# A change to a kernel

A Trainium2 kernel in Tile. Each change is traced through the code before it is run; then its result is given, and at the end why.

## The inputs

From the reference program:

~~~python
D_MODEL = 2048
BATCH = 1
SEQ = 512
DEPTH = 1
PLE_DIM = 256
ATT_HEADS = 16
ATT_HD = 64
ATT_W = ATT_HEADS * ATT_HD
ROT_DIM = ATT_HD // 4
ROPE_THETA = 500000.0
DILATION_CFG = ((128, 1), (512, 4), (2048, 16))
HG_HEADS = 8
HG_DK = 128
HG_DV = 128
HG_W = HG_HEADS * HG_DV
HG_F = HG_HEADS * HG_DK
HG_CHUNK = 64
MIX_W = ATT_W + HG_W
SPLITS = (ATT_W, ATT_W, ATT_W, ATT_W,
          HG_F, HG_F, HG_F, HG_W, HG_W)
IN_W = sum(SPLITS)
SPLIT_IDX = [int(i) for i in np.cumsum(SPLITS)[:-1]]
EPS = 1e-6
NEG = -1e30
DEPTH_2 = 2
HEAD_DIM = 128
RET_HEADS = 6
RET_W = RET_HEADS * HEAD_DIM
RET_CHUNK = 128
DIFF_HEADS = 4
DIFF_QK = HEAD_DIM // 2
DIFF_W = DIFF_HEADS * HEAD_DIM
Q_BLOCK = 128
LRU_W = 768
LRU_BLOCKS = 8
LRU_BW = LRU_W // LRU_BLOCKS
CONV_W = 4
LRU_C = 8.0
D_MIX = RET_W + DIFF_W + LRU_W
SPLIT_SIZES = (RET_W, RET_W, RET_W, RET_W,
               DIFF_W, DIFF_W, DIFF_W, DIFF_W,
               LRU_W, LRU_W)
D_IN = sum(SPLIT_SIZES)
def setup_inputs(seed=0):
    out = dict(first_inputs(seed))
    for name, value in second_inputs(seed + 1).items():
        if name != "x":
            out[name + "_2"] = value
    return out
def setup_inputs(seed=0):
    import zlib
    import numpy as np
    out = dict(_drawn_inputs(seed))
    spreads = {}
    factors = {'lb_fwd': 8.0,
     'lb_bwd': 8.0,
     'diff_lambda_k1_2': 2.853,
     'diff_subln_g_2': 3.597,
     'lru_ba_2': 64.0,
     'lru_bx_2': 63.673,
     'lru_conv_b_2': 3.939}
    for name, (base, spread) in spreads.items():
        noise = np.random.default_rng([zlib.crc32(name.encode()), seed]).standard_normal(out[name].shape)
        drawn = base * np.exp(spread * noise) if base else spread * noise
        out[name] = __import__('jax').numpy.asarray(drawn.astype(out[name].dtype))
    for name, factor in factors.items():
        out[name] = (out[name] * factor).astype(out[name].dtype)
    return out
~~~

## The kernel

This version passes the check below. Parts that the changes do not touch are left out, as marked.

~~~python
import math
from contextlib import ExitStack
import numpy as np
import concourse.bass as bass
import concourse.tile as tile
from concourse import mybir
F32 = mybir.dt.float32
F32R = mybir.dt.float32r
I32 = mybir.dt.int32
U8 = mybir.dt.uint8
AF = mybir.ActivationFunctionType
ALU = mybir.AluOpType
PSUM = bass.MemoryType.PSUM
P = 128
T = 512
D = 2048
KT = D // P
EPS = 1e-6
NEG = -1e30
PI = math.pi
ATT_HD = 64
DILATION_CFG = ((128, 1), (512, 4), (2048, 16))
# ... lines 23 to 25 left out
LB = 96
COLS = [("g_pre", 16), ("pre_norm_g_2", 32), ("diff_subln_g_2", 2), ("g_hg", 1), ("lb_fwd", 16), ("lb_bwd", 16), ("lru_conv_w_2", 48),
        ("lru_conv_b_2", 12)]
COLS_LB = [("lru_ba_2", 16), ("lru_bx_2", 16), ("lru_lambda_2", 16)]
HOMES = (("kf", 1, 1), ("kb", 1, 1), ("w1", 1, 2), ("w2", 1, 2), ("zz", 3, 2), ("zz", 3, 2), ("zz", 3, 2), ("att", 1, 4))
# ... lines 31 to 48 left out
    rot = (pp % 64) < 16
# ... lines 50 to 65 left out
KC = ["ident", "cols"]
class Net:
    def __init__(self, ctx, tc, A, out):
# ... lines 69 to 71 left out
        pool = lambda name, bufs=1, **k: ctx.enter_context(tc.tile_pool(name=name, bufs=bufs, **k))
# ... lines 73 to 78 left out
        self.tab_dram = nc.dram_tensor("tables", [4, P, T], F32, kind="Internal").ap()
        self.xs_dram = nc.dram_tensor("x_stream", [T, D], F32, kind="Internal").ap()
        self.pieces, self.rb, self.last_in = 0, None, None
        self.queue, self.credit, self.spacing, self.vts = [], 0.0, 3.0, {}
        self.col = {}
        K = self.K = {}
        self.ones = self.cp.tile([P, P], F32, name="ones")
        nc.vector.memset(self.ones, 1.0)
        self.param_columns()
        for n in KC:
            a = A["kc_" + n]
            t = self.cp.tile(list(a.shape), F32, name="kc_" + n)
# ... lines 91 to 93 left out
        with tc.high_priority(offset=3 * BIG):
            nc.scalar.activation(self.cp.tile([P, 1], F32, name="act0"), self.ones[:, 0:1], AF.Copy)
# ... lines 96 to 98 left out
        self.ones_r = self.cp.tile([P, P], F32R, name="ones_r")
        nc.vector.tensor_copy(self.ones_r, self.ones)
        self.eps = K["cols"][:, 6:7]
        self.mhalf = self.cp.tile([P, 4], F32, name="mhalf")
        nc.vector.memset(self.mhalf, -0.5)
    def add(self, gen):
        self.queue.append(gen)
    def unit(self):
        while self.queue:
            try:
                next(self.queue[0])
                return True
            except StopIteration:
                self.queue.pop(0)
        return False
    def tick(self, us):
        self.credit += us
        while self.queue and self.credit >= self.spacing:
            self.credit -= self.spacing
            self.unit()
        if not self.queue:
            self.credit = 0.0
    def drain(self):
        while self.unit():
            pass
        self.credit = 0.0
    def const(self, pool, n):
        a = self.A["kc_" + n]
        t = pool.tile(list(a.shape), F32, name="kc_" + n)
        self.nc.scalar.dma_start(t, a)
        self.K[n] = t
    def hp(self):
        return self.tc.high_priority(offset=BIG)
    def bank(self, tag="m", name="mb"):
        if tag == "o":
            return self.mixp.tile([P, T], F32, tag="o", name=name, bufs=1)
        return self.mixp.tile([P, T], F32, tag="m", name=name)
    def in_order(self, on, f):
        if not on:
            return f()
        with ExitStack() as st:
            if self.last_in:
                st.enter_context(self.tc.issue_after(self.last_in.ins))
            self.last_in = f()
        return self.last_in
    def in_turn(self, last, f, n=4):
        for b in range(n):
            with self.tc.issue_after(last.ins):
                last = f(b)
        return last
    def param_columns(self):
        for nm, cols, w in (("pc", COLS, P), ("pl", COLS_LB, LB)):
            n = sum(c for _, c in cols)
            t = self.cp.tile([w, n], F32, name=nm)
            (self.nc.scalar if nm == "pc" else self.nc.gpsimd).dma_start(t, self.A["kc_" + nm])
            at = 0
            for name, c in cols:
                self.col[name] = t[:, at:at + c]
                at += c
    def trig(self, pool, pos, invc, signc, C, S, tag, nb):
        nc, K = self.nc, self.K
        V = nc.vector
        MAGIC = 1.5 * 2.0 ** 23
# ... lines 162 to 164 left out
        ang = pool.tile([P, T], F32, tag=tag, name="ang", bufs=nb)
        kf = pool.tile([P, T], F32, tag=tag, name="kf", bufs=nb)
# ... lines 167 to 177 left out
    def tables(self, pool, tag, nb):
        pos = self.positions(pool, "positions_2", tag, nb, tag)
        for i, (ci, si) in enumerate(((2, 3), (4, 5))):
            C, S = (pool.tile([P, T], F32, tag=tag, name="tab", bufs=nb) for _ in range(2))
            self.trig(pool, pos, ci, si, C, S, tag, nb)
            for j, t in enumerate((C, S)):
                self.nc.gpsimd.dma_start(self.tab_dram[2 * i + j], t)
    def positions(self, pool, name, tag, nb, tag2="gt"):
        nc = self.nc
        a = self.A[name]
        pi = pool.tile([P, T], I32, tag=tag, name="pi", bufs=nb)
        nc.gpsimd.dma_start(pi, bass.AP(tensor=a.tensor, offset=a.offset, ap=[[0, P], [1, T]]))
        pf = pool.tile([P, T], F32, tag=tag2, name="pf", bufs=nb if tag2 == tag else 2)
        nc.vector.tensor_copy(pf, pi)
        return pf
    def rstd(self, out, src, n):
        nc = self.nc
        nc.scalar.activation(out, src, AF.Ln, bias=self.eps[:src.shape[0]], scale=1.0 / n)
        nc.scalar.activation(out, out, AF.Exp, scale=-0.5)
    def wpiece(self, wap, k0, nk, cols, cw, keep=None):
# ... lines 198 to 202 left out
        with self.tc.high_priority(offset=2 * BIG):
            raw = self.wp.tile([P, nk, n], F32, tag="raw", name="raw", bufs=2)
            start = self.pieces <= 2
            for r in ([slice(i, i + 1) for i in range(nk)] if start else [slice(0, nk)]):
                for j, c in enumerate(cols):
                    src = wap[(k0 + r.start) * P:(k0 + r.stop) * P, c:c + cw].rearrange("(a p) c -> p a c", p=P)
                    self.in_order(start, lambda: nc.sync.dma_start(raw[:, r, j * cw:(j + 1) * cw], src))
# ... lines 210 to 212 left out
            for i in range(2):
# ... lines 214 to 219 left out
                hi = pool.tile([P, h, n], F32R, name="whi", **dst[0])
                lo = pool.tile([P, h, n], F32R, name="wlo", **dst[1])
# ... lines 222 to 225 left out
    def proj(self, wap, cols, U, cb, kts=range(KT), before=None, half_first=False, first=False):
        nc = self.nc
        cw = 256
        nm = len(cols) * 2
        nk = 4 // len(cols)
        kts = list(kts)
# ... lines 232 to 235 left out
        acc = [self.accp.tile([P, T], F32, tag="acc", name="acc") for _ in range(nm)]
        for i in range(0, len(steps), nk):
            wk = self.wpiece(wap, steps[i][0], nk, cols, cw)
            mk = [(m, k) for k in range(nk) for m in range(nm)]
            if i == 0 and not half_first and not first or i + nk == len(steps):
                mk = [(m, k) for m in range(nm) for k in range(nk)]
            for j, (m, k) in enumerate(mk):
                if before and j % nm == 0:
                    before(i + j // nm)
                kt, tok = steps[i + k]
                uh, ul = (u[:, tok] for u in U[kt])
# ... lines 247 to 251 left out
                nc.tensor.matmul(d, wk[k][1][:, s], uh, start=False, stop=sp, skip_group_check=half_first)
                if j % nm == nm - 1:
                    self.tick(nm * 0.648 * (tok.stop - tok.start) / T)
        with self.hp():
            for m in range(nm):
                cb(m, acc[m])
    def projT(self, wap, c0, U, cb, kts=range(KT), cw=512, before=None):
# ... lines 259 to 262 left out
        acc = [self.accp.tile([P, T], F32, tag="acc", name="acct") for _ in range(4 // n)]
        dst = [acc[t // n][:, (t % n) * cw:(t % n) * cw + cw] for t in range(4)]
        for i in range(0, KT, nk):
            wk = self.wpiece(wap, kts[i], nk, [c0], cw)
            steps = [(k, t) for k in range(nk) for t in range(4)]
            if n > 1 or i in (0, KT - nk):
                steps = [(k, t) for t in range(4) for k in range(nk)]
            for j, (k, t) in enumerate(steps):
                if before and j % 4 == 0:
                    before(i + j // 4)
# ... lines 273 to 287 left out
    def u_tiles(self):
        return [(self.up.tile([P, T], F32R, name=f"uh{k}"), self.up.tile([P, T], F32R, name=f"ul{k}"))
                for k in range(KT)]
    def mx(self, k):
        return self.mxp.tile([P, T], F32, name=f"mx{k}")
    def load_x(self, xp, U):
        nc, A = self.nc, self.A
        V, G, S_ = nc.vector, nc.gpsimd, nc.scalar
        xt = {}
        homes = list(HOMES)
        def load():
            tag, nb, n = homes.pop(0)
            k = len(xt)
            t = xp.tile([P, n, T], F32, tag=tag, name="xt", bufs=nb)
# ... lines 302 to 312 left out
        ssq = self.cp.tile([P, T], F32, name="rb")
# ... lines 314 to 329 left out
        def square(k):
            with self.tc.issue_after(self.whis[-1].ins):
                S_.activation(ssq if k == 0 else xt[k], xt[k], AF.Square)
            if k:
                with self.tc.issue_after(self.wlos[-1].ins):
                    V.tensor_tensor(ssq, ssq, xt[k], op=ALU.add)
        def finish():
            self.rb = ssq
            self.stream_stats()
        self.input_stats, self.input_square = finish, square
        return row
    def stack_q(self, pool, z):
        nc = self.nc
        a = pool.tile([P, T], F32R, tag="qs", name="qa", bufs=4)
        b = pool.tile([P, T], F32R, tag="qs", name="qb", bufs=4)
        lo, up = slice(0, 64), slice(64, P)
        nc.scalar.activation(a[lo], z[lo], AF.Copy)
        nc.vector.tensor_tensor(a[up], z[lo], a[lo].bitcast(F32), op=ALU.subtract)
        nc.scalar.activation(b[up], z[up], AF.Copy)
        nc.vector.tensor_tensor(b[lo], z[up], b[up].bitcast(F32), op=ALU.subtract)
        return a, b
    def stack_k(self, pool, z):
        nc = self.nc
        res = []
        for r, o in ((slice(0, 64), slice(64, P)), (slice(64, P), slice(0, 64))):
            h = pool.tile([P, T], F32R, tag="ks", name="kh", bufs=8)
            l = pool.tile([P, T], F32R, tag="ks", name="kl", bufs=8)
            nc.scalar.activation(h[r], z[r], AF.Copy)
            nc.vector.tensor_tensor(l[r], z[r], h[r].bitcast(F32), op=ALU.subtract)
            nc.gpsimd.dma_start(h[o], h[r])
            nc.gpsimd.dma_start(l[o], l[r])
            res.append((h, l))
        return res
    def att_round(self, pool, r, U):
        nc, A = self.nc, self.A
        V, G, S_ = nc.vector, nc.gpsimd, nc.scalar
        w = A["w_in"][0]
        rot = {}
        def evac(nm):
            def cb(m, acc):
                z = pool.tile([P, T], F32, tag="qk", name=nm, bufs=4)
                S_.activation(z, acc, AF.Copy)
                rot[nm, m] = z
            return cb
        def vcb(t, ps):
            for i, v in enumerate(vts):
                p2 = ps[:, i * P:(i + 1) * P].rearrange("p (h e) -> p h e", e=64)
                S_.activation(v[:, t, :, 0:64], p2, AF.Copy, scale=self.rc[:, t:t + 1])
                V.scalar_tensor_tensor(v[:, t, :, 64:128], p2, self.rc[:, t:t + 1], v[:, t, :, 0:64].bitcast(F32),
                                       op0=ALU.mult, op1=ALU.subtract)
        self.proj(w, [OFF1["aq"] + 256 * r], U, evac("q"))
        self.proj(w, [OFF1["ak"] + 256 * r], U, evac("k"))
        if r % 2 == 0:
            vts = self.vts["a"] = [pool.tile([P, 4, 2, P], F32R, tag="va", name="va", bufs=5) for _ in range(4)]
            self.projT(w, OFF1["av"] + 256 * r, U, vcb)
        return rot, self.vts["a"][2 * (r % 2):2 * (r % 2) + 2]
    def att_mix(self, pool, r, rot, vts, C, S, zsw):
        nc = self.nc
        V, G, S_ = nc.vector, nc.gpsimd, nc.scalar
        stk = {}
        for m in range(2):
            for i, nm in enumerate(("q", "k")):
                z, sw = rot[nm, m], zsw[i]
                for b in (0, 64):
                    S_.dma_start(sw[b:b + 8], z[b + 8:b + 16])
                    S_.dma_start(sw[b + 8:b + 16], z[b:b + 8])
                G.tensor_tensor(sw[0:80], sw[0:80], S[0:80], op=ALU.mult)
                V.tensor_tensor(z, z, C, op=ALU.mult)
                V.tensor_tensor(z[0:80], z[0:80], sw[0:80], op=ALU.add)
                stk[nm, m] = (self.stack_q if nm == "q" else self.stack_k)(pool, z)
        sms, halves, po = {}, {}, {}
        LAG = 2
        for i in range(16 + LAG + 1):
            yield
            if i < 16:
                hd, qt = divmod(i, 4)
                m, sub = divmod(hd, 2)
                q, (kh, kl) = stk["q", m][sub], stk["k", m][sub]
                qs = q[:, qt * P:(qt + 1) * P]
                ps = self.bank()
                nc.tensor.matmul(ps, qs, kh, start=True, stop=False)
                nc.tensor.matmul(ps, qs, kl, start=False, stop=True)
                sm = pool.tile([P, T], F32, tag="sm", name="sm", bufs=4)
                st = pool.tile([P, 4], F32, tag="st", name="st", bufs=6)
# ... lines 414 to 422 left out
            if 0 <= n < 16:
                qi = n % 2
                if qi == 0:
                    halves[n // 2] = (pool.tile([P, 4, 256], F32R, tag="ph", name="ph", bufs=2),
                                      pool.tile([P, 4, 256], F32R, tag="pl", name="pl", bufs=2))
                ph, pl = halves[n // 2]
                sm = sms.pop(n)
                pt = self.bank()
                for j in range(4):
# ... lines 432 to 437 left out
            if n >= 1 and n % 2 == 1:
                hd, hf = divmod(n // 2, 2)
                m, sub = divmod(hd, 2)
                ph, pl = halves.pop(n // 2)
                if hf == 0:
                    po[hd] = self.bank("o", "po")
                dst = po[hd][:, hf * 256:(hf + 1) * 256]
                for j in range(4):
                    vs = vts[hd // 2][:, j, hd % 2, :]
                    nc.tensor.matmul(dst, vs, ph[:, j, :], start=j == 0, stop=False)
                    nc.tensor.matmul(dst, vs, pl[:, j, :], start=False, stop=j == 3)
                if hf == 1:
                    if sub == 0:
                        self.mixed[2 * r + m] = self.mx(2 * r + m)
                    o, p = self.mixed[2 * r + m], po.pop(hd)
                    tmp = pool.tile([64, T], F32, tag="ot", name="ot", bufs=1)
                    S_.activation(tmp, p[64:P], AF.Copy)
                    V.tensor_tensor(o[64 * sub:64 * sub + 64], p[0:64], tmp, op=ALU.add)
    def hg_round(self, pool, r, U, state, first=False, before=None):
        nc, A = self.nc, self.A
        V, G, S_ = nc.vector, nc.gpsimd, nc.scalar
        w = A["w_in"][0]
        qs, fs, fbs = {}, {}, {}
        later = []
        def scaled(acc, t, then):
            if first:
                S_.activation(t, acc, AF.Copy)
                def rest():
                    V.tensor_tensor(t, t, self.rb, op=ALU.mult)
                    then(t)
                if self.rb:
                    rest()
                else:
                    later.append(rest)
            else:
                V.tensor_tensor(t, acc, self.rb, op=ALU.mult)
                then(t)
        def qcb(m, acc):
            q = qs[m] = pool.tile([P, T], F32, tag="hq", name="hq", bufs=4)
            scaled(acc, q, lambda q: S_.activation(q, q, AF.Silu))
        def fcb(store, o):
            def cb(m, acc):
                f = store[m] = pool.tile([P, T], F32, tag=f"hf{o}", name="hf", bufs=4)
                c = o + 2 * r + m
                def then(f):
                    S_.activation(f, f, AF.Sigmoid)
                    if "lb" not in state:
                        with self.tc.issue_after(self.row_done.ins):
                            state["lb"] = self.lower_bounds(pool)
                    lbc, omc = state["lb"]
                    (V if first else G).tensor_scalar(f, f, omc[:, c:c + 1], lbc[:, c:c + 1], op0=ALU.mult, op1=ALU.add)
                scaled(acc, f, then)
            return cb
        def stats(i):
            if first and i in (0, 4, 8):
                for k in range(6 * (i // 4), min(6 * (i // 4) + 6, KT)):
                    self.input_square(k)
            if first and i == 12:
                self.input_stats()
                for f in later:
                    f()
        cq, cf = qcb, fcb(fs, 0)
        def both(m, acc):
            (cq if m < 2 else cf)(m % 2, acc)
        self.proj(w, [OFF1["hq"] + 256 * r, OFF1["hff"] + 256 * r], U, both, before=before, first=first)
        self.proj(w, [OFF1["hfb"] + 256 * r], U, fcb(fbs, 8), before=stats)
        for m in range(2):
            self.add(self.hg_head(pool, 2 * r + m, qs[m], fs[m], fbs[m]))
        if r % 2 == 0:
            self.head_v(pool, "vh", w, OFF1["hv"] + 256 * r, U, 2 * r, 4)
    def head_v(self, pool, tag, wap, c0, U, h0, n, bufs=6):
        vts = []
        for h in range(0, n, 2):
            vts.append(pool.tile([P, 4, 256], F32, tag=tag, name=tag, bufs=bufs // 2))
        def vcb(t, ps):
            for h in range(n if t == 3 else 0):
                self.vts[h0 + h] = vts[h // 2][:, :, h % 2 * P:(h % 2 + 1) * P]
            for h, v in enumerate(vts):
                self.nc.scalar.activation(v[:, t, :], ps[:, h * 256:(h + 1) * 256], AF.Copy, scale=self.rc[:, t:t + 1])
        self.projT(wap, c0, U, vcb, cw=n * P)
    def hg_head(self, pool, h, q, f, fb):
        nc = self.nc
        V, G, S_ = nc.vector, nc.gpsimd, nc.scalar
        for _ in range(0 if h else 4):
            yield
        kb = pool.tile([P, T], F32, tag="kb", name="kb")
        kf = pool.tile([P, T], F32, tag="kf", name="kf")
        S_.activation(kb, fb, AF.Copy, bias=1.0, scale=-1.0)
        S_.activation(kf, f, AF.Copy, bias=1.0, scale=-1.0)
        att = pool.tile([P, 4 * T], F32, tag="att", name="att")
        dgv = att.rearrange("p (a b) -> p a b", a=4)
        diag = bass.AP(tensor=att.tensor, offset=att.offset, ap=[list(att.ap[0]), [T + P, 4], [1, P]])
        kk = pool.tile([P, T], F32, tag="sq", name="kk", bufs=2)
        G.tensor_tensor(kk, kb, kf, op=ALU.add)
        w1 = pool.tile([P, 2, T], F32, tag="w1", name="w1")
        w2 = pool.tile([P, 2, T], F32, tag="w2", name="w2")
# ... lines 534 to 536 left out
        def operands(lv):
            m = 1 << lv
            z = pool.tile([P, 2, T], F32, tag="zz", name="zz", bufs=3)
            if lv == 0:
# ... lines 541 to 544 left out
                t3 = pool.tile([P, 3, 256], F32, tag="t3a", name="t3")
# ... lines 546 to 562 left out
            if lv < 8:
# ... lines 564 to 570 left out
                if lv < 7:
                    tn = pool.tile([P, 3, nb // 2], F32, tag=("t3a", "t3b")[lv % 2], name="t3")
# ... lines 573 to 575 left out
        zs = {0: operands(0)}
        yield
        ps = self.bank()
        for t in range(4):
# ... lines 580 to 582 left out
        for lv in range(9):
            if lv < 8:
                zs[lv + 1] = operands(lv + 1)
            yield
            z = zs.pop(lv)
            qz, kz = z[:, 0], z[:, 1]
            if lv < 7:
# ... lines 590 to 613 left out
        while h not in self.vts:
            yield
        vt = self.vts.pop(h)
        vs = pool.tile([P, 2, 4, P], F32R, tag="w1", name="vs")
        vh, vl = vs[:, 0], vs[:, 1]
# ... lines 619 to 621 left out
        def split(t):
            a = rows[t] = pool.tile([P, 2, T], F32R, tag="zz", name="as", bufs=3)
            S_.activation(a[:, 0], dgv[:, t, :], AF.Copy)
            V.tensor_tensor(a[:, 1], dgv[:, t, :], a[:, 0].bitcast(F32), op=ALU.subtract)
        split(0)
        split(1)
        yield
        po = self.bank("o", "ho")
        for t in range(4):
            if t % 2 == 0:
                yield
            a = rows.pop(t)
            nc.tensor.matmul(po, vh[:, t, :], a[:, 0], start=t == 0, stop=False)
            nc.tensor.matmul(po, vh[:, t, :], a[:, 1], start=False, stop=False)
            nc.tensor.matmul(po, vl[:, t, :], a[:, 0], start=False, stop=t == 3)
            if t < 2:
                split(t + 2)
        yield from self.head_norm(pool, po, 8 + h, self.col["g_hg"][:, 0:1], ("zz", 3, pool))
    def head_norm(self, pool, po, k, g, hl):
        nc = self.nc
        V, S_ = nc.vector, nc.scalar
        sq = pool.tile([P, T], F32, tag="sq", name="sq", bufs=2)
        S_.activation(sq, po, AF.Square)
        tag, bufs, hp = hl
        h2 = hp.tile([P, 2, T], F32R, tag=tag, name="sqs", bufs=bufs) if tag == "zz" else None
        hi, lo = (h2[:, i] if h2 is not None else hp.tile([P, T], F32R, tag=tag, name="sqs", bufs=bufs)
                  for i in range(2))
        S_.activation(hi, sq, AF.Copy)
        V.tensor_tensor(lo, sq, hi.bitcast(F32), op=ALU.subtract)
        yield
        yield
        ps = self.bank()
        nc.tensor.matmul(ps, self.ones_r, hi, start=True, stop=False)
        nc.tensor.matmul(ps, self.ones_r, lo, start=False, stop=True)
        self.rstd(sq, ps, P)
        o = self.mx(k)
        if g is None:
            V.tensor_tensor(o, po, sq, op=ALU.mult)
        else:
            V.scalar_tensor_tensor(o, po, g, sq, op0=ALU.mult, op1=ALU.mult)
        self.mixed[k] = o
    def gates(self, pool, wap, off, n, base, U):
        nc = self.nc
        for g0 in range(0, n, 2):
            def cb(m, acc, g0=g0):
                k = base + g0 + m
                t = pool.tile([P, T], F32, tag="gt", name="gt", bufs=2)
                nc.vector.tensor_tensor(t, acc, self.rb, op=ALU.mult)
                nc.scalar.activation(t, t, AF.Silu)
                while k not in self.mixed:
                    self.unit()
                nc.gpsimd.tensor_tensor(self.mixed[k], self.mixed[k], t, op=ALU.mult)
            self.proj(wap, [off + 128 * g0], U, cb)
    def lower_bounds(self, pool):
        nc = self.nc
        V = nc.vector
        lb = pool.tile([P, 16], F32, name="lb")
        om = pool.tile([P, 16], F32, name="om")
        e = pool.tile([P, 4, 8], F32, name="lbe")
        for i, n in enumerate(("lb_fwd", "lb_bwd")):
            c = self.col[n]
            mxx = e[:, 3]
# ... lines 684 to 692 left out
    def tok_rows(self, pool, wap, gi, U, order, evac, X, fresh, before=None, more=None, at=None, src=None):
        nc = self.nc
        V, S_ = nc.vector, nc.scalar
        a = self.A["kc_gb"]
        yt = [[self.mx(4 * t + i) for i in range(4)] for t in range(4)]
        ss = pool.tile([P, 4, 6], F32, tag="ss", name="ss", bufs=2)
        V.memset(ss, EPS)
        gb = {}
        def gains(c):
            g = gb[c] = pool.tile([P, T], F32, tag="gb", name="gb", bufs=2)
            S_.dma_start(g, bass.AP(tensor=a.tensor, offset=a.offset + gi * D + c, ap=[[0, P], [1, T]]))
        def out(t, c, n, acc):
            b = c // T * T
            o = slice(c - b, c - b + n)
            i = (c + 256) // T
            ins, rest = evac(t, c, n, acc, yt[t][c // T][:, o], gb[b][:, o], ss[:, t, i:i + 1])
            if src is not None and t == 3 and i < 4:
                with self.tc.issue_after(ins.ins):
                    S_.dma_start(X[i], src[i * P:(i + 1) * P, :])
            if c == 1792:
                return rest
            rest()
# ... lines 715 to 728 left out
        for t in range(4):
            acc = self.accp.tile([P, T], F32, tag="acc", name="accl")[:, 0:256]
# ... lines 731 to 738 left out
            with self.tc.high_priority(offset=3 * BIG):
                rest = out(t, 1792, 256, acc)
                r = pool.tile([P, 2], F32, tag="r", name="r", bufs=2)
# ... lines 742 to 747 left out
    def tok_rstd(self, r, tmp, ss):
        self.nc.vector.tensor_reduce(tmp, ss, mybir.AxisListType.X, ALU.add)
        self.nc.gpsimd.tensor_tensor(r, tmp, self.mhalf[:, 0:r.shape[1]], op=ALU.pow)
# ... lines 751 to 769 left out
    def first_half(self, U, X, g, i0=8):
        def at(t, i):
            n = 16 * (t - 2) + i - i0
            if n >= 0 and n % 3 == 0 and n < 24:
                self.new_rows(U, X, 0, g, n // 3 * 2)
        return at
    def keep_stream(self, pool, X):
        self.ss = self.cp.tile([P, 4, 5], F32, name="ssx")
        self.nc.vector.memset(self.ss, EPS)
        for t in range(4):
            for i in range(4):
                sq = pool.tile([P, T], F32, tag="sq", name="sq")
                self.nc.scalar.activation(sq, X[t][:, i * T:(i + 1) * T], AF.Square, scale=D ** -0.5,
                                          accum_out=self.ss[:, t, i:i + 1])
            self.nc.gpsimd.dma_start(self.xs_dram[t * P:(t + 1) * P, :], X[t])
    def token_stats(self):
        nc = self.nc
        r = self.cp.tile([P, 4], F32, name="rct")
        self.rc = self.cp.tile([P, 4], F32, name="rc")
        self.tok_rstd(self.rc, r, self.ss)
        rb = self.rb = self.cp.tile([P, T], F32, name="rb")
        ps = self.bank()
        for t in range(4):
            c = slice(t * P, (t + 1) * P)
            nc.vector.tensor_scalar(rb[:, c], self.ident, self.rc[:, t:t + 1], None, op0=ALU.mult)
            nc.tensor.matmul(ps[:, c], self.ones, rb[:, c], start=True, stop=True)
        nc.scalar.activation(rb, ps, AF.Copy)
    def lru_entry(self, l, U, X):
        g = self.col["pre_norm_g_2"][:, 16 * l:16 * l + 16]
        ks = list(range(NH, KT, 2)) + list(range(0, NH, 2))
        def before(i):
            if i >= 4 and ks:
                self.new_rows(U, X, 1, g, ks.pop(0))
        self.lru_first(l, U, lambda run: run(before=before, half_first=True))
    def split(self, U, k, src, s=slice(0, T), g=None):
        nc = self.nc
        uh, ul = (u[:, s] for u in U[k])
        src = src[:, s]
        if g is None:
            nc.scalar.activation(uh, src, AF.Copy)
            nc.vector.tensor_tensor(ul, src, uh.bitcast(F32), op=ALU.subtract)
        else:
            gc = g[:, k:k + 1]
            nc.scalar.activation(uh, src, AF.Copy, scale=gc)
            nc.vector.scalar_tensor_tensor(ul, src, gc, uh.bitcast(F32), op0=ALU.mult, op1=ALU.subtract)
    def stream_stats(self):
# ... lines 816 to 822 left out
        rc = self.cp.tile([P, 4], F32, name="rc")
# ... lines 824 to 828 left out
    def first_block(self):
        nc, A, tc = self.nc, self.A, self.tc
        U = self.u_tiles()
        self.mixed = {}
        w = A["w_in"][0]
        with tc.tile_pool(name="hg", bufs=1, reuse_waits="tile") as pool:
            K = self.K
            K["masks"] = pool.tile([P, 7 * P], U8, name="masks")
# ... lines 837 to 839 left out
            def before(i):
                if i == 0:
                    row(1)
                row(i + 2)
            state = {}
            self.spacing = 2.66
            self.hg_round(pool, 0, U, state, True, before)
            for r in range(1, 4):
# ... lines 848 to 850 left out
        with tc.tile_pool(name="at", bufs=1, reuse_waits="tile") as pool:
            C = pool.tile([P, T], F32, name="ropec")
            S = pool.tile([P, T], F32, name="ropes")
            zsw = [pool.tile([P, T], F32, name=f"zsw{i}") for i in range(2)]
            self.const(pool, "logc")
            self.trig(pool, self.positions(pool, "positions", "sm", 4), 0, 1, C, S, "sm", 4)
            for t in (C, S):
                nc.gpsimd.tensor_tensor(t, t, self.rb, op=ALU.mult)
            for z in zsw:
                nc.gpsimd.memset(z, 0.0)
            self.spacing = 3.2
            for r in range(4):
                self.add(self.att_mix(pool, r, *self.att_round(pool, r, U), C, S, zsw))
            self.gates(pool, w, OFF1["ag"], 8, 0, U)
            self.drain()
        with tc.tile_pool(name="h1", bufs=1, reuse_waits="tile") as pool:
            X = [pool.tile([P, D], F32, name=f"x{t}") for t in range(4)]
            order = list(range(6)) + list(range(8, 16)) + [6, 7]
            U = self.u_tiles()
            for k in order:
                self.split(U, k, self.mixed[k])
            es = {}
            sq = lambda: pool.tile([P, T], F32, tag="sq", name="sq")
            def gated(t, c, n, acc, y, g, ss):
                ins = nc.scalar.activation(y, acc, AF.Sigmoid)
                nc.vector.tensor_tensor(y, y, es[t, c // T][:, c % T:c % T + n], op=ALU.mult)
                nc.scalar.activation(sq()[:, :n], y, AF.Square, scale=D ** -0.5, accum_out=ss)
                return ins, lambda: nc.vector.tensor_tensor(y, y, g, op=ALU.mult)
            def load(c):
                if c == 512:
                    self.tables(pool, "e", EB)
                elif c == 1024:
                    self.pT = self.load_p(pool)
# ... lines 884 to 887 left out
            for c in (0, 1):
                for _ in self.ple_cols(pool, c, es):
                    n += 1
                    if n >= 4:
                        self.new_rows(U, X, 1, None, ks.pop(0))
            def before(i):
                if ks:
                    self.new_rows(U, X, 1, None, ks.pop(0))
            def more(c):
                self.drain()
                if c in (512, 1024):
                    self.spacing = 6.0
                    self.add(self.ple_cols(pool, c // 512 + 1, es))
            self.tok_rows(pool, A["w_pg"][0], 1, U, range(KT), gated, X, lambda t, i: None, before, more,
# ... lines 902 to 905 left out
    def plain(self, sq):
        def evac(t, c, n, acc, y, g, ss):
            ins = self.nc.scalar.activation(sq()[:, :n], acc, AF.Square, scale=D ** -0.5, accum_out=ss)
            return ins, lambda: self.nc.vector.tensor_tensor(y, acc, g, op=ALU.mult)
        return evac
    def load_p(self, pool):
        nc = self.nc
        res = []
        for k in range(2):
            x = pool.tile([P, T], F32, tag="e", name="pin", bufs=EB)
            nc.gpsimd.dma_start(x, self.A["kc_pt"][:, k, :])
            h = pool.tile([P, T], F32R, name=f"ph{k}")
            lo = pool.tile([P, T], F32R, name=f"pl{k}")
            nc.scalar.activation(h, x, AF.Copy)
            nc.vector.tensor_tensor(lo, x, h.bitcast(F32), op=ALU.subtract)
            res.append((h, lo))
        return res
    def ple_cols(self, pool, c, es):
        nc = self.nc
        wk = self.wpiece(self.A["w_pp"][0], 0, 2, [c * T], T)
        for t in range(4):
# ... lines 927 to 933 left out
            es[t, c] = pool.tile([P, T], F32, tag="e", name="e", bufs=EB)
            nc.scalar.activation(es[t, c], ps, AF.Copy)
            yield
    def log_sigmoid8(self, pool):
        nc = self.nc
        V, S_ = nc.vector, nc.scalar
        x = self.col["lru_lambda_2"]
        n = 16
        t = pool.tile([LB, 5, n], F32, name="lst")
        e, z, z2, a, out = (t[:, i] for i in range(5))
        S_.activation(e, x, AF.Abs)
        S_.activation(e, e, AF.Exp, scale=-1.0)
# ... lines 946 to 956 left out
    def lru_weights(self, pool, l):
        nc = self.nc
        self.lw = {}
        for n in ("wa", "wx"):
            raw = pool.tile([LB, 8, LB], F32, tag="lw", name="lw")
            nc.gpsimd.dma_start(raw, self.A[f"lru_{n}_2"][l].rearrange("b i o -> i b o"))
            yield
            yield
            tag = "w" + {"wa": "q", "wx": "k"}[n]
            hi = pool.tile([LB, 8, LB], F32R, tag="hi" + tag, name="hi" + n)
            lo = pool.tile([LB, 8, LB], F32R, tag="lo" + tag, name="lo" + n)
# ... lines 968 to 970 left out
    def lru_first(self, l, U, then):
        self.xs = {}
        cols = [OFF2["lx"], OFF2["lx"] + 256]
        then(lambda **kw: self.proj(self.A["w_in_2"][l], cols, U, self.lru_rows(0), **kw))
    def lru_rows(self, c0):
        nc = self.nc
        def cb(m, acc):
            k = c0 + m
            t = self.xs[k] = self.mx(10 + k)
            if k < 4:
                nc.scalar.activation(t, acc, AF.Copy)
            else:
                nc.vector.tensor_tensor(t, acc, self.rb, op=ALU.mult)
        return cb
    def lru(self, pool, lp, l, U, ls8):
        def before(i):
            if i == 12:
                self.token_stats()
                for k in range(4):
                    self.nc.gpsimd.tensor_tensor(self.xs[k], self.xs[k], self.rb, op=ALU.mult)
        self.proj(self.A["w_in_2"][l], [OFF2["lx"] + 512], U, self.lru_rows(4), before=before)
        self.add(self.lru_mix(pool, lp, l, self.xs, ls8))
    def lru_mix(self, pool, lp, l, xs, ls8):
        nc = self.nc
        V, G, S_ = nc.vector, nc.gpsimd, nc.scalar
        cw, cb = self.col["lru_conv_w_2"], self.col["lru_conv_b_2"]
        bias = {"wa": self.col["lru_ba_2"], "wx": self.col["lru_bx_2"]}
        def shared(i):
            for b in range(4):
                r0, r1 = max(LB * b, P * i), min(LB * b + LB, P * i + P)
                if r0 < r1:
                    yield b, slice(r0 - LB * b, r1 - LB * b), slice(r0 - P * i, r1 - P * i)
        yield from self.lru_weights(lp, l)
        for g in range(2):
            x = [self.mx(b) for b in range(4)]
            for i in range(3):
                k = 3 * g + i
                c = lp.tile([P, T], F32, tag="cv", name="cv", bufs=2)
# ... lines 1009 to 1014 left out
                for b, d, s in shared(i):
                    G.dma_start(x[b][d], c[s])
                yield
            hl = {}
            def split(b):
                hi = pool.tile([LB, T], F32R, tag="pr", name="xh", bufs=4)
                lo = pool.tile([LB, T], F32R, tag="pr", name="xl", bufs=4)
                S_.activation(hi, x[b][:LB], AF.Copy)
                V.tensor_tensor(lo, x[b][:LB], hi.bitcast(F32), op=ALU.subtract)
                hl[b] = hi, lo
            yield
            split(0)
            split(1)
            yield
            yield
            rr, ii, th = {}, {}, {}
            for b in range(4):
                yield
                xh, xl = hl.pop(b)
                rr[b] = self.mx(4 + b)[:LB]
                ii[b] = (self.mx(8 + b) if b < 2 else lp.tile([P, T], F32, tag=f"gi{b}", name=f"gi{b}"))[:LB]
                for gate, t in (("wa", rr[b]), ("wx", ii[b])):
# ... lines 1037 to 1046 left out
            for b in range(4):
                th[b] = pool.tile([LB, T], F32, tag="pr", name="th", bufs=4)
                G.tensor_tensor(ii[b], ii[b], x[b][:LB], op=ALU.mult)
            last = self.in_turn(last, lambda b: S_.activation(th[b], rr[b], AF.Tanh, scale=lc[b]))
            yield
            last = self.in_turn(last, lambda b: S_.activation(rr[b], rr[b], AF.Exp, scale=lc[b]))
            for b in range(4):
# ... lines 1054 to 1056 left out
                V.scalar_tensor_tensor(th[b], xb, 1.0, th[b], op0=ALU.add, op1=ALU.mult)
            yield
            yield
            self.in_turn(last, lambda b: S_.activation(th[b], th[b], AF.Sqrt, scale=-1.0))
            for b in range(4):
                V.tensor_tensor(ii[b], ii[b], th[b], op=ALU.mult)
                V.tensor_tensor_scan(x[b][:LB], rr[b], ii[b], 0.0, ALU.mult, ALU.add)
            for i in range(3):
                k = 10 + 3 * g + i
                o = self.mx(k)
                for b, d, s in shared(i):
                    G.dma_start(o[s], x[b][d])
                self.mixed[k] = o
    def rope(self, pool, acc, C, S, half, name, nb):
        nc = self.nc
        V, G = nc.vector, nc.gpsimd
        z = pool.tile([P, T], F32, tag="qk", name=name, bufs=nb)
        t = pool.tile([P, T], F32, tag="rt", name="rt", bufs=2)
        self.copied = nc.scalar.activation(z, acc, AF.Copy)
        for b in range(0, P, 2 * half):
            for d, s in ((b, b + half), (b + half, b)):
                V.tensor_tensor(t[d:d + half], z[s:s + half], S[s:s + half], op=ALU.mult)
        V.tensor_tensor(z, z, C, op=ALU.mult)
        G.tensor_tensor(z, z, t, op=ALU.add)
        return z
    def qkv(self, pool, w, q, k, v, U, C, S, half, nb, h0, nv, vbufs):
        nc = self.nc
        rot = {}
        def mk(nm):
            def cb(m, acc):
                rot[nm, m] = self.rope(pool, acc, C, S, half, nm, nb)
            return cb
        self.proj(w, [q], U, mk("q"))
        self.proj(w, [k], U, mk("k"))
        if nv:
            self.head_v(pool, "v", w, v, U, h0, nv, vbufs)
        return rot
    def ret_round(self, pool, lp, l, r, U, C, S):
        nc, A = self.nc, self.A
        V, S_ = nc.vector, nc.scalar
        w = A["w_in_2"][l]
        rot = self.qkv(pool, w, OFF2["rq"] + 256 * r, OFF2["rk"] + 256 * r, OFF2["rv"] + 256 * r, U, C, S, 64, 6,
                       2 * r, (4, 0, 2)[r], 6)
        self.add(self.ret_mix(pool, lp, l, r, rot))
    def ret_mix(self, pool, lp, l, r, rot):
        nc = self.nc
        V, S_ = nc.vector, nc.scalar
        for _ in range(3 if r == 0 else 0):
            yield
        for m in range(2):
            h = 2 * r + m
            dec = pool.tile([P, T], F32, tag="dec", name="dec", bufs=2)
            lg = float(np.log1p(-np.power(np.float32(2.0), np.float32(-5.0 - h))))
            with self.tc.issue_after(self.copied.ins):
                S_.activation(dec, self.K["delta"], AF.Exp, scale=lg, bias=self.K["cols"][:, 8:9])
            q, k = rot["q", m], rot["k", m]
            hl = {}
            for nm, z in (("q", q), ("k", k)):
                hi = lp.tile([P, T], F32R, tag="hiw" + nm, name="rh")
                lo = lp.tile([P, T], F32R, tag="low" + nm, name="rl")
                S_.activation(hi, z, AF.Copy)
                V.tensor_tensor(lo, z, hi.bitcast(F32), op=ALU.subtract)
                hl[nm] = hi, lo
            (qh, ql), (kh, kl) = hl["q"], hl["k"]
            v = self.vts.pop(h)
            vh = lp.tile([P, 3, P], F32R, tag="gi2", name="rvh")
            vl = lp.tile([P, 3, P], F32R, tag="gi3", name="rvl")
# ... lines 1124 to 1126 left out
            for i in range(6):
                yield
                if i < 4:
                    n = T - i * P
                    c = slice(i * P, (i + 1) * P)
                    ps = self.bank()[:, :n]
                    if i < 3:
# ... lines 1134 to 1136 left out
                        lo = pool.tile([P, T], F32R, tag="pr", name="ral", bufs=4)[:, :n]
                        hi = pool.tile([P, T], F32R, tag="pr", name="rah", bufs=4)[:, :n]
                        x = pool.tile([P, T], F32, tag="gt", name="rax", bufs=2)[:, :n]
# ... lines 1140 to 1143 left out
                    else:
                        nc.tensor.matmul(ps, k[:, c], q[:, i * P:], start=True, stop=True)
                        a[i] = pool.tile([P, T], F32, tag="pr", name="ra", bufs=4)[:, :n]
                        V.tensor_tensor(a[i], ps, dec[:, :n], op=ALU.mult)
                j = i - 2
                if j >= 0:
                    if j == 0:
                        po = self.bank("o", "ro")
                    d = po[:, j * P:]
                    if j < 3:
# ... lines 1154 to 1160 left out
    def diff_lambda(self, pool, l, lam_init):
        nc, A = self.nc, self.A
        V, S_ = nc.vector, nc.scalar
        v = pool.tile([P, 4, 64], F32, tag="dlv", name="dlv")
# ... lines 1165 to 1167 left out
        e = pool.tile([P, 4], F32, tag="dle", name="dle")
# ... lines 1169 to 1174 left out
    def diff_round(self, pool, l, r, U, C, S, lam, gs):
        nc, A = self.nc, self.A
        V, G, S_ = nc.vector, nc.gpsimd, nc.scalar
        w = A["w_in_2"][l]
        rot = self.qkv(pool, w, OFF2["dq"] + 256 * r, OFF2["dk"] + 256 * r, OFF2["dv"], U, C, S, 32, 4,
                       0, 0 if r else 4, 4)
        self.add(self.diff_mix(pool, l, r, rot, lam, gs))
    def diff_mix(self, pool, l, r, rot, lam, gs):
        nc = self.nc
        V, S_ = nc.vector, nc.scalar
        stk = [(self.stack_q(pool, rot["q", m]), self.stack_k(pool, rot["k", m])) for m in range(2)]
        W, pTs, po = {}, {}, {}
        LAG = 3
        for i in range(8 + LAG + 1):
            yield
            if i < 8:
# ... lines 1191 to 1195 left out
                for c in range(2):
# ... lines 1197 to 1201 left out
                    sm = pool.tile([P, T], F32, tag="pr", name="sm", bufs=8)
                    st = pool.tile([P, 4], F32, tag="st", name="st", bufs=6)
# ... lines 1204 to 1216 left out
            if 0 <= j < 8:
# ... lines 1218 to 1222 left out
                pTs[j] = pool.tile([P, T], F32, tag="pT", name="pT", bufs=2)
# ... lines 1224 to 1238 left out
    def second_layer(self, l, U, ls8):
# ... lines 1240 to 1242 left out
        self.mixed = {}
        with tc.tile_pool(name=f"tab{l}", bufs=1, reuse_waits="tile") as tp:
            tabs = {}
            for nm in "rd":
                tabs[nm] = (tp.tile([P, T], F32, name="C" + nm), tp.tile([P, T], F32, name="S" + nm))
            self.const(tp, "delta")
            self.const(tp, "causal")
            gs = tp.tile([P, 1], F32, name="gs")
            nc.vector.tensor_scalar(gs, self.col["diff_subln_g_2"][:, l:l + 1], 1.0 - lam_init, None, op0=ALU.mult)
            lam = self.diff_lambda(tp, l, lam_init)
            with tc.tile_pool(name=f"ret{l}", bufs=1, reuse_waits="tile") as pool:
                with tc.tile_pool(name=f"lru{l}", bufs=1, reuse_waits="tile") as lp:
# ... lines 1255 to 1264 left out
            with tc.tile_pool(name=f"dif{l}", bufs=1, reuse_waits="tile") as pool:
# ... lines 1266 to 1272 left out
        with tc.tile_pool(name=f"h2{l}", bufs=1, reuse_waits="tile") as pool:
            U = self.u_tiles()
            for k in order:
                self.split(U, k, self.mixed[k])
            X = [pool.tile([P, D], F32, name=f"x{t}") for t in range(4)]
            sq = lambda: pool.tile([P, T], F32, tag="sq", name="sq")
            def store(t, i):
                o = slice(i * T, (i + 1) * T)
                (nc.sync if i % 2 else nc.scalar).dma_start(self.out[0][t * P:(t + 1) * P, o], X[t][:, o])
# ... lines 1282 to 1288 left out
    def run(self):
        U = self.first_block()
        with self.tc.issue_after(self.row_done.ins):
            ls8 = self.log_sigmoid8(self.cp)
        for l in range(2):
            U = self.second_layer(l, U, ls8)
BIG = 10 ** 6
NH = 6
EB = 8
HALF = [slice(0, T // 2), slice(T // 2, T)]
WARM = 10
_INS = ["x", "positions", "w_in", "w_out", "w_pg", "w_pp", "positions_2", "w_in_2", "diff_lambda_q1_2",
        "diff_lambda_k1_2", "diff_lambda_q2_2", "diff_lambda_k2_2", "lru_wa_2", "lru_wx_2", "w_out_2"]
def by_columns(inputs, cols, w):
    return np.concatenate([np.asarray(inputs[n]).reshape(-1, w).T for n, _ in cols], axis=1)
def build(nc, arrays):
    A = {n: nc.dram_tensor("in_" + n, a.shape, mybir.dt.from_np(a.dtype), kind="ExternalInput").ap()
         for n, a in arrays.items()}
    out = nc.dram_tensor("out_0", (1, T, D), F32, kind="ExternalOutput").ap()
    with tile.TileContext(nc, schedule_with_timeline_sim=True) as tc:
        with ExitStack() as ctx:
            ctx.enter_context(tc.manual_schedule(engines={mybir.EngineType.PE}))
            Net(ctx, tc, A, out).run()
def host_arrays(inputs):
    arrays = {n: np.ascontiguousarray(np.asarray(inputs[n])) for n in _INS}
    for n, a in shape_constants().items():
        arrays["kc_" + n] = a
    x = np.asarray(inputs["x"])[0]
    arrays["kc_xt"] = np.ascontiguousarray(x.T.reshape(KT, P, T).transpose(1, 0, 2))
    arrays["kc_pt"] = np.ascontiguousarray(np.asarray(inputs["p"]).reshape(T, 2, P).transpose(2, 1, 0))
    arrays["kc_gb"] = np.concatenate([np.asarray(inputs[n]).reshape(-1, D) for n in ("g_post", "g_ple", "post_norm_g_2")])
    arrays["kc_pc"] = np.ascontiguousarray(by_columns(inputs, COLS, P))
    arrays["kc_pl"] = np.ascontiguousarray(by_columns(inputs, COLS_LB, LB))
    return arrays
def kernel(**inputs):
    import concourse.bacc as bacc
    from concourse.bass_utils import run_bass_kernel_spmd
    nc = bacc.Bacc("TRN2", target_bir_lowering=False, num_devices=1, dynamic_dma_scratch_size=4096)
    arrays = host_arrays(inputs)
    build(nc, arrays)
    r = run_bass_kernel_spmd(nc, [{"in_" + n: a for n, a in arrays.items()}], core_ids=[0])
    return r.results[0]["out_0"]
~~~

## The check

Each version is built for the chip and then run in the instruction-level simulator with its race detector on. The run must end, and the outputs must be finite and agree with the reference within bounds. A version can fail by a data race, a semaphore race, a deadlock, NaN or inf, wrong values, a read of memory that it has not written, or a refusal by the build. The simulator fills memory that was never written with NaN and refuses most reads of bytes that still belong to an earlier tile. Tile gives a tile its slot at its first write; tiles of one tag take their slots in the order in which the code first writes them, while other ready work may be reordered; a deadlock over slots is found when the kernel is built.

## Change 1, to the kernel above

~~~diff
--- before.py
+++ after.py
@@ -387,20 +387,30 @@
         nc = self.nc
         V, G, S_ = nc.vector, nc.gpsimd, nc.scalar
         stk = {}
-        for m in range(2):
+        def swap(m):
             for i, nm in enumerate(("q", "k")):
                 z, sw = rot[nm, m], zsw[i]
                 for b in (0, 64):
-                    S_.dma_start(sw[b:b + 8], z[b + 8:b + 16])
-                    S_.dma_start(sw[b + 8:b + 16], z[b:b + 8])
+                    G.dma_start(sw[b:b + 8], z[b + 8:b + 16])
+                    G.dma_start(sw[b + 8:b + 16], z[b:b + 8])
+        def rotate(m):
+            for i, nm in enumerate(("q", "k")):
+                z, sw = rot[nm, m], zsw[i]
                 G.tensor_tensor(sw[0:80], sw[0:80], S[0:80], op=ALU.mult)
                 V.tensor_tensor(z, z, C, op=ALU.mult)
                 V.tensor_tensor(z[0:80], z[0:80], sw[0:80], op=ALU.add)
                 stk[nm, m] = (self.stack_q if nm == "q" else self.stack_k)(pool, z)
+        swap(0)
+        yield
+        rotate(0)
         sms, halves, po = {}, {}, {}
         LAG = 2
         for i in range(16 + LAG + 1):
             yield
+            if i == 2:
+                swap(1)
+            if i == 4:
+                rotate(1)
             if i < 16:
                 hd, qt = divmod(i, 4)
                 m, sub = divmod(hd, 2)
@@ -858,7 +868,7 @@
                 nc.gpsimd.tensor_tensor(t, t, self.rb, op=ALU.mult)
             for z in zsw:
                 nc.gpsimd.memset(z, 0.0)
-            self.spacing = 3.2
+            self.spacing = 3.1
             for r in range(4):
                 self.add(self.att_mix(pool, r, *self.att_round(pool, r, U), C, S, zsw))
             self.gates(pool, w, OFF1["ag"], 8, 0, U)
~~~

### Trace

1. The diff, hunk by hunk.
 - `att_mix` head: the `for m in range(2)` body becomes `swap(m)` (DMAs from `z` rows into `zsw[0]`, `zsw[1]`) and `rotate(m)` (multiplies, add, stacks; tags "qk", "qs", "ks").
 - The swap DMAs move from `S_` to `G`.
 - `swap(0)`, then an added `yield`, then `rotate(0)`; `swap(1)` at `i == 2`, `rotate(1)` at `i == 4`.
 - `first_block`: `self.spacing` goes from 3.2 to 3.1, so `tick` hands out units at another rate.

2. Operands of the moved DMAs. `G.dma_start(sw[b:b + 8], z[b + 8:b + 16])` is F32 to F32, SBUF to SBUF, 8 partitions of 2 KiB. No cast, no transpose, no PSUM. `stack_k` already issues larger copies on the same queue. The Trainium skill's page on DMA says that two DMAs on one queue are not ordered and that only the completion count orders a dependent access. Tile emits that wait for `G.tensor_tensor(sw[0:80], ...)` and for the in-place write of `z`. Legal.

3. Is `zsw` overwritten too early? Order in one mix: swap(0), rotate(0), swap(1), rotate(1). swap(1) writes `sw` after rotate(0) read it, a tracked WAR. Generators run one after the other from `self.queue[0]`, so the next mix's swap(0) follows. Rows 16 to 63 hold the memset zeros and are only multiplied by S. Nothing goes wrong here.

4. Is `stk[..., 1]` ready when used? `hd, qt = divmod(i, 4)`, `m, sub = divmod(hd, 2)`: i = 0..7 use m = 0, i = 8 is the first with m = 1. rotate(1) ran at i = 4. The order of first writes in "qs" (2 then 2) and "ks" (4 then 4) is unchanged.

5. Could the longer life of the m = 1 `z` tiles deadlock "qk" (bufs 4)? The next round's k0 and k1 evacuations need the slots whose last readers are in rotate(1) of the previous mix. In round 2, mix 1's rotate(1) is traced during projT, while mix 0's i = 15 matmul is already earlier in PE order. None of rotate(1)'s inputs is a later PE instruction, and the non-PE engines may reorder. No cycle.

6. Unit counting, needed because `gates` interleaves with the queue. In `proj` with one column group, nm = 2, nk = 4, tok is all of T: each of 16 k-tiles ticks 2 * 0.648 = 1.296, so 20.736 per proj. projT's tick is in left-out lines; it does 64 (k, t) steps of 512 columns, and at the same 0.648 each that is 41.472. This rate is an assumption. Also left out is the end of the "hg" block; its heads use the closing pool, so the queue should be empty at the start of attention, with credit 0.

7. Totals after mix 0 is added: round 1 gives 41.472, round 2 adds 82.944 (124.416), round 3 adds 41.472 (165.888). The four gate projections add 20.736 each: 186.624, 207.360, 228.096, 248.832. After round 2, 124.416 / 3.1 gives 40 units; mix 1 still has its tail to run, so the queue does not empty and the credit is not reset.

8. Yields. Before: 19 per mix (i = 0..18), so iteration i of mix r runs in unit 19r + i + 2. Now: 20 per mix, iteration i in unit 20r + i + 3. The final iteration runs in the call that raises StopIteration, which goes straight on to the next generator; the formula counts that correctly.

9. What does a gate need? `while k not in self.mixed: self.unit()` tests only the key. The key is set at `if sub == 0: self.mixed[2 * r + m] = self.mx(2 * r + m)`, together with rows 0:64. Rows 64:128 are written for sub = 1, four heads' steps later, by `V.tensor_tensor(o[64 * sub:64 * sub + 64], ...)`. So the key is not a proof that the tile is full. Is the spacing what keeps it right?

10. Iteration of the PV step: the assignment of its `n` is among left-out lines. The range `16 + LAG + 1` and the test `n >= 1 and n % 2 == 1` without an upper bound fit n = i - LAG - 1 = i - 3; with n = i - 2 the extra iteration would do nothing. With i - 3, head 3's second half (n = 15) falls at i = 18; head 2's (n = 11) at i = 14.

11. Version before: k = 7 is r = 3, m = 1. Its upper half is written in unit 57 + 18 + 2 = 77. Units at the last gate callback: 248.832 / 3.2 = 77.76, so 77. Exactly enough, which agrees with the kernel passing.

12. Version after: the key 7 is set in unit 60 + 14 + 3 = 77; the upper half is written in unit 60 + 18 + 3 = 81. Units run: 248.832 / 3.1 = 80.27, so 80. Unit 81 would need 251.1. At the last callback, m = 1, k = 7: the key is present, the while loop runs no unit, and `nc.gpsimd.tensor_tensor(self.mixed[k], self.mixed[k], t, op=ALU.mult)` is traced over all 128 partitions. The write of rows 64:128 comes only in `self.drain()` after `gates`.

13. Would Tile repair the order? Dependencies follow code order. The multiply is recorded first, so the later half write becomes a WAW after it. No schedule lets the multiply see rows 64:128 of this `mx7` tile filled. These rows have never been written under this tile: they are fresh memory, or bytes of whatever held the slot before.

14. Other gates. Gate 0 (60 units) needs 21; gate 1 (66) needs 41; gate 2 (73) needs 61. For k = 6 in gate 3 the upper half is at i = 10, unit 73, and 80 have run. Only k = 7 misses, by one unit.

15. "va" (bufs 5): round 2's fourth v tile takes the slot of mix 1's first v tile, last read at i = 10, unit 33, before projT ends at 40 units. This closes.

16. Weighing. DMA engine change, `zsw` reuse and slot order hold. The added yield costs four units over four mixes, while the lower spacing buys only three (77 to 80). The gate for block 7 then reads a half-written tile on every schedule; it is met as an unwritten read before any wrong value could be compared. The uncertainty is the hidden `n` and the hidden projT tick. The forecast is a read of unwritten memory.

Verdict before the run: it reads memory that it has not written, or goes out of bounds (chance of passing: 17 in 100).

### Result

The version read memory that it had not written, or went out of bounds.

~~~text
RuntimeError: Attempt to read data for sbuf tensor mx7_8763 (id: 1347) accessed memory that's partially uninitialized
~~~

## Trying a fix

Steps 9 and 12 found this fault. In the message, `mx7` is key 7's tile, partly unwritten: rows 64:128. Its suffix 8763 and id 1347 only label the instance. The repair must publish the key after both halves, so that `gates` itself runs the missing unit at any spacing.

~~~diff
--- before.py
+++ after.py
@@ -459,9 +459,11 @@
                 if hf == 1:
                     if sub == 0:
-                        self.mixed[2 * r + m] = self.mx(2 * r + m)
-                    o, p = self.mixed[2 * r + m], po.pop(hd)
+                        whole = self.mx(2 * r + m)
+                    p = po.pop(hd)
                     tmp = pool.tile([64, T], F32, tag="ot", name="ot", bufs=1)
                     S_.activation(tmp, p[64:P], AF.Copy)
-                    V.tensor_tensor(o[64 * sub:64 * sub + 64], p[0:64], tmp, op=ALU.add)
+                    V.tensor_tensor(whole[64 * sub:64 * sub + 64], p[0:64], tmp, op=ALU.add)
+                    if sub == 1:
+                        self.mixed[2 * r + m] = whole
     def hg_round(self, pool, r, U, state, first=False, before=None):
         nc, A = self.nc, self.A
~~~

With key 7 absent, the last gate callback runs unit 81, whose half write is then recorded before the multiply. Tile allocation and first writes keep their order, and that unit's matmuls still follow the last gate projection. The new risk is that the unit now runs inside `hp()` while a "gt" tile is live; its "ot" tile and banks need nothing from the multiply. A left-out line could still depend on the early key, which is unlikely. Chance of passing: 88 in 100.

The patched version passed the check.

The pass confirms that this key placement lets the check end clean; the patched version was not run on a chip. The patch cures the fault: the half write is recorded before the multiply. It keeps all of the change and may only run units earlier, inside a gate callback. Unit 81 rests on the left-out tick of `projT` and definition of `n`. `head_norm` and `lru_mix` already set their keys after the last write.

## Why change 1 failed

The rule comes from the code: dependencies follow trace order, so a key that a consumer tests before it is traced has to be set after the tile's last partial write, unless something else ensures that this write is traced before the consumer. `while k not in self.mixed` tests nothing else. Before the change only the unit count protected the multiply, likely by no margin: 77 units run and 77 needed. A chip would be harmed too: rows 64:128 would be gated from whatever bytes they held, then overwritten by ungated attention.

The trace in hindsight. The trace's forecast was right. Step 12 decided it: 80 units run, 81 needed, key 7 already set in unit 77; recounted on the trace's assumptions, these hold.

Step 9 is false in "four heads' steps later": the `sub` = 1 write comes at i = 18 against i = 14, four iterations, which is one head.

Steps 6 and 7 assumed the tick of `projT` and an empty queue at the start; step 10 inferred `n` = i - 3 from the range and the missing upper bound. The message agrees with step 14's claim that only k = 7 misses, though a run that stops there does not prove each count, and neither does the pass of the patched version, which no longer depends on them. On step 13's doubt between fresh memory and old bytes, the message says that the simulator counts part of the tile as uninitialized, which fits fresh memory.

To carry over. When a change adds a `yield` or alters `spacing` in queued generators, check whether the key a consumer waits on is set after the last partial write. If it is set earlier, recount which unit finishes each shared tile and whether that unit is still traced before the consumer.
